# A change to a kernel

A Trainium2 kernel in Tile. Each change is traced through the code before it is run; then its result is given, and at the end why.

## The inputs

From the reference program:

~~~python
D_MODEL = 1024
BATCH = 1
SEQ = 256
DEPTH = 1
ATTN_HEAD_DIM = 64
ATTN_Q_HEADS = 16
ATTN_KV_HEADS = 2
ATTN_GROUP = ATTN_Q_HEADS // ATTN_KV_HEADS
ATTN_WIDTH = ATTN_Q_HEADS * ATTN_HEAD_DIM
ATTN_KV_WIDTH = ATTN_KV_HEADS * ATTN_HEAD_DIM
WINDOW = 128
ATTN_BLOCK = 128
HGRN_EXPAND = 128
HGRN_HEADS = D_MODEL // HGRN_EXPAND
HGRN_K = HGRN_EXPAND
HGRN_V = D_MODEL // HGRN_HEADS
HGRN_KEY_WIDTH = HGRN_HEADS * HGRN_K
HGRN_WIDTH = HGRN_HEADS * HGRN_V
CHUNK = 64
FFN_HIDDEN = -(-(8 * D_MODEL) // (3 * 256)) * 256
EPS = 1e-6
NEG_INF = -1e30
IN_SPLITS = (ATTN_WIDTH, ATTN_KV_WIDTH, ATTN_KV_WIDTH,
             HGRN_KEY_WIDTH, HGRN_KEY_WIDTH, HGRN_WIDTH, HGRN_WIDTH,
             D_MODEL, D_MODEL)
IN_WIDTH = sum(IN_SPLITS)
D_MIX = D_MODEL
SSD_WIDTH = D_MIX // 2
ATTN_WIDTH_2 = D_MIX - SSD_WIDTH
SSD_HEAD_DIM = 64
SSD_HEADS = SSD_WIDTH // SSD_HEAD_DIM
SSD_GROUPS = 2
SSD_HPG = SSD_HEADS // SSD_GROUPS
SSD_STATE = 128
SSD_CONV = 4
SSD_CHUNK = CHUNK
def setup_inputs(seed=0):
    out = dict(first_inputs(seed))
    for name, value in second_inputs(seed + 1).items():
        if name != "x":
            out[name + "_2"] = value
    return out
def setup_inputs(seed=0):
    import zlib
    import numpy as np
    out = dict(_drawn_inputs(seed))
    spreads = {}
    factors = {'b_in': 5.032,
     'attn_sinks': 8.0,
     'hgrn_lb_logits': 8.0,
     'hgrn_norm_g': 3.268,
     'norm_mix_w_2': 2.731,
     'ssd_conv_b_2': 8.0,
     'ssd_norm_w_2': 3.632,
     'norm_ffn_w_2': 3.052,
     'd_skip_2': 21.665}
    for name, (base, spread) in spreads.items():
        noise = np.random.default_rng([zlib.crc32(name.encode()), seed]).standard_normal(out[name].shape)
        drawn = base * np.exp(spread * noise) if base else spread * noise
        out[name] = __import__('jax').numpy.asarray(drawn.astype(out[name].dtype))
    for name, factor in factors.items():
        out[name] = (out[name] * factor).astype(out[name].dtype)
    return out
~~~

## The kernel

This version passes the check below. Parts that the changes do not touch are left out, as marked.

~~~python
from collections import defaultdict
import heapq
import einops
import numpy as np
import concourse.bass as bass
import concourse.tile as tile
from concourse import mybir
F32 = mybir.dt.float32
F32R = mybir.dt.float32r
U8 = mybir.dt.uint8
AF = mybir.ActivationFunctionType
ALU = mybir.AluOpType
P = 128
S = 256
D = 1024
KD = D // P
FF = 2816
NFF = FF // P
EPS = 1e-6
RAW = 1040
NRAW, NW, NT2 = 5, 5, 17
T_AQ, T_AK, T_HQ, T_HF, T_HG, T_GA, T_GB = 0, 8, 10, 18, 34, 42, 50
VEC = [
# ... lines 24 to 28 left out
VOFF = {}
# ... lines 30 to 33 left out
NV = _o
ROW = [("sinks", 16), ("dt_bias", 8), ("a_log", 8), ("b_v", 1152), ("c", 1024)]
NR0 = 32
ROFF = {}
_o = 0
# ... lines 39 to 41 left out
NR = _o
NCST = 128 + 128 + 384 + 128
OPT = dict(
# ... lines 45 to 49 left out
LAT = {
# ... lines 51 to 53 left out
TABLE = {AF.Exp: 6, AF.Ln: 6, AF.Sigmoid: 2, AF.Silu: 18}
SET6 = "natural_log_exp_and_others"
PARTS = [list(range(6)), [6, 7]]
class VTile:
    def __init__(self, name, shape, dtype, pool, tag, bufs):
        self.name, self.shape, self.dtype, self.pool, self.tag, self.bufs = name, shape, dtype, pool, tag, bufs
        self.psum = pool == "psum"
        self.real = None
        self.writes, self.reads = [], []
        self.left = 0
        self.live = False
        self.seq = 0
class Ref:
    __slots__ = ("t", "chain", "p0", "p1", "ids")
    def __init__(self, t, chain, p0, p1, ids):
        self.t, self.chain, self.p0, self.p1, self.ids = t, chain, p0, p1, ids
    def __getitem__(self, idx):
        if not isinstance(idx, tuple):
            idx = (idx,)
        a, b = idx[0].start or 0, idx[0].stop
        b = self.p1 - self.p0 if b is None else b
        return Ref(self.t, self.chain + (("i", idx),), self.p0 + a, self.p0 + b, self.ids[(slice(None),) + idx[1:]])
    def rearrange(self, pat, **kw):
        return Ref(self.t, self.chain + (("r", pat, kw),), self.p0, self.p1, einops.rearrange(self.ids, pat, **kw))
    def to_broadcast(self, shape):
        return Ref(self.t, self.chain + (("b", shape),), self.p0, self.p1, self.ids)
    def bitcast(self, dt):
        return Ref(self.t, self.chain + (("c", dt),), self.p0, self.p1, self.ids)
    @property
    def n(self):
        return self.ids.size
    def region(self):
        if self.t.psum:
            return (0, P, 0, 1 << 30)
        return (self.p0, self.p1, int(self.ids.min()), int(self.ids.max()) + 1)
    def real(self):
        x = self.t.real
        for c in self.chain:
            if c[0] == "i":
                x = x[c[1]]
            elif c[0] == "r":
                x = x.rearrange(c[1], **c[2])
            elif c[0] == "b":
                x = x.to_broadcast(c[1])
            else:
                x = x.bitcast(c[1])
        return x
def _real(x):
    return x.real() if isinstance(x, Ref) else x
def _hit(a, b):
    return a[0] < b[1] and b[0] < a[1] and a[2] < b[3] and b[2] < a[3]
class Op:
    __slots__ = ("i", "eng", "dur", "fn", "deps", "succ", "tiles", "key", "table", "ndep", "ready", "start", "end", "nbytes", "cnt", "alts")
class Program:
    def __init__(self, tc):
        self.tc, self.nc = tc, tc.nc
        self.ops = []
        self.T = 0.0
        self.keyfn = None
        self.tags = {}
        self.seqs = defaultdict(int)
    def tile(self, shape, dtype, tag, name, bufs=1, pool="sb"):
        t = VTile(name, list(shape), dtype, pool, tag, bufs)
        assert self.tags.setdefault((pool, tag), bufs) == bufs, (tag, bufs)
        t.seq = self.seqs[pool, tag]
        self.seqs[pool, tag] += 1
        ids = np.arange(int(np.prod(shape[1:])), dtype=np.int32).reshape([1] + list(shape[1:]))
        return Ref(t, (), 0, shape[0], ids)
    def op(self, eng, dur, fn, reads, writes, table=None, key=None, nbytes=0):
        o = Op()
        o.i, o.eng, o.dur, o.fn, o.table, o.nbytes = len(self.ops), eng, dur, fn, table, nbytes
        o.cnt = 1
        o.alts = {eng: (dur, fn, table)}
        deps = set()
        tiles = {}
# ... lines 129 to 135 left out
        for r in writes:
# ... lines 137 to 141 left out
            for j, w in r.t.reads:
                if _hit(g, w):
                    deps.add(j)
            cov = lambda w: g[0] <= w[0] and w[1] <= g[1] and g[2] <= w[2] and w[3] <= g[3]
            r.t.writes = [(j, w) for j, w in r.t.writes if not cov(w)]
            r.t.reads = [(j, w) for j, w in r.t.reads if not cov(w)]
# ... lines 148 to 155 left out
        o.key = key
        if eng == "PE":
            self.T += dur / 1e3
        self.ops.append(o)
        return o
    def act(self, out, in_, func, bias=None, scale=None, accum_out=None, key=None):
        nap = sum(isinstance(x, Ref) for x in (bias, scale))
        dur = out.n * 0.8333 + (51 if in_.t.psum else 93) + 93 * nap + (93 if accum_out is not None else 0)
        reads = [in_] + [x for x in (bias, scale) if isinstance(x, Ref)]
        writes = [out] + ([accum_out] if accum_out is not None else [])
        def fn():
            kw = {}
            if bias is not None:
                kw["bias"] = _real(bias)
            if scale is not None:
                kw["scale"] = _real(scale)
            if accum_out is not None:
                kw["accum_out"] = accum_out.real()
            self.nc.scalar.activation(out.real(), in_.real(), func, **kw)
        return self.op("ACT", dur, fn, reads, writes, TABLE.get(func), key)
    def either(self, out, in_, scale=None, bias=None, func=AF.Copy, key=None):
        o = self.act(out, in_, func, bias=bias, scale=scale, key=key)
        nap = sum(isinstance(x, Ref) for x in (bias, scale))
        dur = out.n * (1.0417 if in_.t.psum else 0.5208) + 68 + 61 * nap
        def f():
            v = self.nc.vector
            if scale is None and bias is None:
                v.tensor_copy(out.real(), in_.real())
            elif bias is None:
                v.tensor_scalar(out=out.real(), in0=in_.real(), scalar1=_real(scale), scalar2=None, op0=ALU.mult)
            elif scale is None:
                v.tensor_scalar(out=out.real(), in0=in_.real(), scalar1=_real(bias), scalar2=None, op0=ALU.add)
            else:
                v.tensor_scalar(out=out.real(), in0=in_.real(), scalar1=_real(scale), scalar2=_real(bias), op0=ALU.mult, op1=ALU.add)
        o.alts["DVE"] = (dur, f, None)
        return o
    def square(self, out, in_, accum_out=None, key=None):
        o = self.act(out, in_, AF.Square, accum_out=accum_out, key=key)
        def f():
            if accum_out is None:
                self.nc.vector.tensor_tensor(out=out.real(), in0=in_.real(), in1=in_.real(), op=ALU.mult)
            else:
                self.nc.vector.scalar_tensor_tensor(
                    out=out.real(), in0=in_.real(), scalar=1.0, in1=in_.real(), op0=ALU.mult, op1=ALU.mult,
                    accum_out=accum_out.real())
        if not in_.t.psum:
            o.alts["DVE"] = (out.n * 1.0417 + 68, f, None)
        return o
    def tt(self, out, in0, in1, op, key=None):
        f = lambda: self.nc.vector.tensor_tensor(out=out.real(), in0=in0.real(), in1=in1.real(), op=op)
        return self.op("DVE", out.n * 1.0417 + 68, f, [in0, in1], [out], key=key)
    def stt(self, out, in0, scalar, in1, op0, op1, accum_out=None, key=None):
        def f():
            kw = {} if accum_out is None else {"accum_out": accum_out.real()}
            self.nc.vector.scalar_tensor_tensor(
                out=out.real(), in0=in0.real(), scalar=_real(scalar), in1=in1.real(), op0=op0, op1=op1, **kw)
        reads = [in0, in1] + ([scalar] if isinstance(scalar, Ref) else [])
        writes = [out] + ([accum_out] if accum_out is not None else [])
        dur = out.n * 1.0417 + 68 + (61 if isinstance(scalar, Ref) else 0)
        return self.op("DVE", dur, f, reads, writes, key=key)
    def ts(self, out, in0, s1, s2, op0, op1=None, key=None):
        def f():
            kw = {} if op1 is None else {"op1": op1}
            self.nc.vector.tensor_scalar(out=out.real(), in0=in0.real(), scalar1=_real(s1), scalar2=_real(s2), op0=op0, **kw)
        sc = [s for s in (s1, s2) if isinstance(s, Ref)]
        dur = out.n * (1.0417 if in0.t.psum else 0.5208) + 68 + 61 * len(sc)
        return self.op("DVE", dur, f, [in0] + sc, [out], key=key)
    def vec(self, dur, fn, reads, writes, key=None):
        return self.op("DVE", dur, fn, reads, writes, key=key)
    def mm(self, out, lhsT, rhs, start, stop, key=None):
        fast = lhsT.t.dtype == F32R
        dur = rhs.n * (0.4167 if fast else 1.6667) + 1
        f = lambda: self.nc.tensor.matmul(out.real(), lhsT.real(), rhs.real(), start=start, stop=stop)
        return self.op("PE", dur, f, [lhsT, rhs], [out], key=key)
    def group(self, calls, key=None):
        dur = sum(c[2].n * 0.4167 + 1 for c in calls)
        def f():
            for out, a, b, start, stop in calls:
                self.nc.tensor.matmul(out.real(), a.real(), b.real(), start=start, stop=stop)
        o = self.op("PE", dur, f, [x for c in calls for x in (c[1], c[2])], [calls[0][0]], key=key)
        o.cnt = len(calls)
        return o
    def batch(self, calls, key=None):
        dur = sum(c[2].n * 1.6667 + 1 for c in calls)
        def f():
            for out, a, b, start, stop in calls:
                self.nc.tensor.matmul(out.real(), a.real(), b.real(), start=start, stop=stop)
        return self.op("PE", dur, f, [x for c in calls for x in (c[1], c[2])], [c[0] for c in calls], key=key)
    def tr(self, out, in_, ident, key=None):
        f = lambda: self.nc.tensor.transpose(out.real(), in_.real(), ident.real())
        return self.op("PE", 107, f, [in_, ident], [out], key=key)
    def dma(self, out, src, nbytes, key=None, eng="SP"):
        reads = [src] if isinstance(src, Ref) else []
        writes = [out] if isinstance(out, Ref) else []
        f = lambda: {"SP": self.nc.sync, "ACT": self.nc.scalar}[eng].dma_start(out=_real(out), in_=_real(src))
        return self.op(eng, 475, f, reads, writes, key=self.T if key is None else key, nbytes=nbytes)
    def schedule(self):
        ops = self.ops
# ... lines 254 to 262 left out
        for o in ops:
            for t in o.tiles:
                left[id(t)] = t.left
                t.live = False
                t.avail = 0.0
        cand = {e: {} for e in ("PE", "ACT", "DVE", "SP", "POOL")}
        def enter(o):
            for e in o.alts:
                cand[e][o.i] = o
# ... lines 272 to 280 left out
        def gate(o):
            g = 0.0
            need = None
            for t in o.tiles:
                if not t.live:
                    k = (t.pool, t.tag)
                    if t.bufs == 1 and t.seq != nxt[k]:
                        return None
                    need = need or defaultdict(int)
# ... lines 290 to 300 left out
        while n_done < len(ops):
# ... lines 302 to 304 left out
            for e, c in cand.items():
# ... lines 306 to 308 left out
                for o in c.values():
# ... lines 310 to 314 left out
                    tb = o.alts[e][2]
                    if tb is not None and tb != table and o.key > cur + ahead:
                        held = True
                        continue
                    r = max(o.ready[e], g, fe)
                    s = o.key
                    if tb is not None and tb != table:
                        s += tp
                    if e != o.eng:
                        z = cur > OPT["split"]
                        if free[o.eng] <= r + (altw if z else OPT["altw1"]) or o.key + (altp if z else OPT["altp1"]) > cur:
                            continue
                    lst.append((s, o.i, r, o))
                    if dmin is None or r < dmin:
                        dmin = r
                if dmin is not None and (best is None or dmin < best[0]):
                    best = (dmin, e, lst)
            if best is None:
                if held and ahead < 1e8:
                    ahead = 1e9
                    continue
# ... lines 336 to 340 left out
            pick = a
            if e != "SP":
                later = [x for x in lst if dmin + 1e-6 < x[2] <= dmin + la and x[2] < dmin + a[3].alts[e][0]]
                if later:
                    b = min(later)
                    if b[0] < a[0] - (b[2] - dmin) / 1e3 * law:
                        pick = b
            _, _, st, o = pick
            o.eng = e
            o.dur, o.fn, o.table = o.alts[e]
            if o.table is not None and o.table != table:
                st = max(st, free[e] + 1283)
                table = o.table
# ... lines 354 to 367 left out
            for x in o.alts:
                del cand[x][o.i]
            if o.cnt > 1 and e == "PE":
                cur = max(cur, o.key)
            order.append(o)
# ... lines 373 to 378 left out
            for j in o.succ:
                x = ops[j]
                x.ndep -= 1
                for xe in x.ready:
                    lat = 0 if e == "SP" else LAT.get((e, xe), 130)
                    x.ready[xe] = max(x.ready[xe], o.end + lat)
                if x.ndep == 0:
                    enter(x)
        self.time = max(o.end for o in ops)
        order.sort(key=lambda o: (o.start, o.i))
        return order
    def emit(self, order, pools):
        nc = self.nc
        table = None
        with self.tc.manual_schedule():
            for o in order:
                for t in o.tiles:
                    if t.real is None:
                        t.real = pools[t.pool].tile(t.shape, t.dtype, tag=t.tag, name=t.name, bufs=t.bufs)
                if o.eng == "ACT" and o.table is not None and o.table != table:
                    table = o.table
                    if table == 6:
                        nc.scalar.preload_act_table_set(SET6)
                o.fn()
def record(pr, d):
    act, either, square, tt, stt, ts, mm, tr, dma, vec = pr.act, pr.either, pr.square, pr.tt, pr.stt, pr.ts, pr.mm, pr.tr, pr.dma, pr.vec
    nc = pr.nc
    ALL = slice(None)
    def big(tag, name, dtype=F32, shape=None):
        return pr.tile(shape or [P, KD, S], dtype, tag, name)
    def t2(shape, name):
        return pr.tile(shape, F32, "t2", name, NT2)
    def bank(shape=None):
        return pr.tile(shape or [P, 512], F32, "ps", "ps", 8, "psum")
    def bank2():
        return bank([P, 2, S])
    def pair(tag, name):
        return big(tag + "h", name + "h", F32R), big(tag + "l", name + "l", F32R)
    def pair_sh(tag, name, m0):
        x = big(tag + "h", name + "h", F32R, [P, KD, S + 2]), big(tag + "l", name + "l", F32R, [P, KD, S + 2])
        sh = mod[:, m0:m0 + 8].rearrange("p (k o) -> p k o", o=1).to_broadcast([P, KD, 2])
        act(x[0][:, :, S:S + 2], sh, AF.Copy)
        tt(x[1][:, :, S:S + 2], sh, x[0][:, :, S:S + 2].bitcast(F32), ALU.subtract)
        return x
    def hl_of(t):
        return lambda k: (t[0][:, k, :], t[1][:, k, :])
    def memset(t, val):
        pr.op("POOL", 300, lambda: nc.gpsimd.memset(t.real(), val), [], [t], key=-1.0)
    cst_t = pr.tile([P, NCST], F32, "cst", "cst_t")
    vec_t = pr.tile([P, NV], F32, "vec", "vec_t")
    row_t = pr.tile([P, NR0], F32, "row", "row_t")
    bv_t = big("ml", "bv_t", shape=[P, 1152])
    crow = pr.tile([P, D], F32, "crow", "crow")
    mod = pr.tile([P, 48], F32, "mod", "mod")
    fac = pr.tile([P, 2, 8], F32, "fac", "fac")
    g1e = pr.tile([P, 8], F32, "g1e", "g1e")
    lbt = pr.tile([P, 4, 8], F32, "lbt", "lbt")
    nbf = pr.tile([P, 8], F32, "nbf", "nbf")
    bq = pr.tile([P, 8], F32, "bq", "bq")
    nsink = pr.tile([P, 16], F32, "nsink", "nsink")
    cmask_t = pr.tile([P, 2, P], U8, "cmask", "cmask_t")
    ones = {}
    for nm, v in (("d", 1.0 / D), ("s", 1.0 / 512), ("1", 1.0)):
        ones[nm] = pr.tile([P, P], F32, "ones" + nm, "ones_" + nm)
        memset(ones[nm], v)
    eps = pr.tile([P, 1], F32, "eps", "eps")
    memset(eps, EPS)
    rc0 = pr.tile([P, 1], F32, "rc0", "rc0")
    eps2 = pr.tile([P, 1], F32, "eps2", "eps2")
    memset(eps2, EPS * EPS)
    keep = pr.tile([P, 512], F32, "keep", "keep")
    memset(keep, 1.0)
    memset(keep.rearrange("p (c l) -> p c l", l=64)[:, :, 0:1], 0.0)
    aTs = []
    for i in range(2):
        t = pr.tile([P, 2, 2, P], F32, f"aT{i}", f"aT{i}")
        memset(t, 0.0)
        aTs.append(t)
    ident, utri = cst_t[:, 0:128], cst_t[:, 128:256]
    amask, smask = cst_t[:, 256:640], cst_t[:, 640:768]
    lb, omlb = lbt[:, 0], lbt[:, 1]
    def V(name, i=0, n=1):
        o, w = VOFF[name]
        return vec_t[:, o + i:o + i + n]
    def R(name):
        o, w = ROFF[name]
        return row_t[:, o:o + w]
    def wload(src, n):
        T = pr.T
        raw = pr.tile([P, RAW], F32, "raw", "raw", NRAW)
        dma(raw[:, :n], src, n * 512, key=T - 30)
        wh = pr.tile([P, RAW], F32R, "wh", "wh", NW)
        wl = pr.tile([P, RAW], F32R, "wl", "wl", NW)
        either(wh[:, :n], raw[:, :n], key=T - OPT["lead"])
        tt(wl[:, :n], raw[:, :n], wh[:, :n].bitcast(F32), ALU.subtract, key=T - OPT["lead"])
        return wh, wl
    def mm3(ps, w, i, hl, k, first, last):
        hi, lo = hl(k)
        a, b = w[0][:, i * P:(i + 1) * P], w[1][:, i * P:(i + 1) * P]
        pr.group([(ps, a, hi, first, False), (ps, a, lo, False, False), (ps, b, hi, False, last)])
    def gemm(ps, src, hl, nk=KD):
        for k0 in range(0, nk, 8):
            n = min(8, nk - k0)
            w = wload(src[:, k0:k0 + n, :], n * P)
            for i in range(n):
                mm3(ps, w, i, hl, k0 + i, k0 + i == 0, k0 + i == nk - 1)
    def gemm_multi(ws, pss, hl, parts):
        order = [k for p in parts for k in p]
        for part in parts:
            for j in range(len(pss)):
                for k in part:
                    mm3(pss[j], ws[j], k, hl, k, k == order[0], k == order[-1])
    def split(hi, lo, src):
        either(hi, src)
        tt(lo, src, hi.bitcast(F32), ALU.subtract)
    def rsq(out, x, bias=None):
        act(out, x, AF.Ln, bias=(eps if bias is None else bias)[:, 0:1])
        act(out, out, AF.Exp, scale=-0.5)
    class Stats:
        def __init__(self, n, w=None, tail=True):
            self.n, self.w, self.f, self.tail = n, w, 0, tail
            self.acc = [pr.tile([P, S], F32, f"acc{i}", f"acc{i}") for i in range(1 if w is None else 2)]
        def add(self, src):
            f = self.f
            self.f += 1
            if f == self.n - 1 and self.tail:
                self.last = pr.tile([P, S], F32, "sql", "sql")
                square(self.last, src)
                return
            if f == 0:
                square(self.acc[0], src)
                if self.w is not None:
                    ts(self.acc[1], self.acc[0], self.w(f), None, ALU.mult)
                return
            sq = pr.tile([P, S], F32, "sq", "sq", 2)
            square(sq, src)
            tt(self.acc[0], self.acc[0], sq, ALU.add)
            if self.w is not None:
                stt(self.acc[1], sq, self.w(f), self.acc[1], ALU.mult, ALU.add)
        def parts(self, which=0):
            return [self.acc[which]] + ([self.last] if self.tail else [])
        def rows(self, ones, which=0, bias=None):
            ps = bank()
            parts = self.parts(which)
            for i, a in enumerate(parts):
                mm(ps[:, :S], ones, a, i == 0, i == len(parts) - 1)
            r = pr.tile([P, S], F32, f"r{which}", "r")
            rsq(r, ps[:, :S], bias)
            return r
        def cols(self, ones):
            ps = bank()
            parts = self.parts()
            for t in range(2):
                for i, a in enumerate(parts):
                    mm(ps[:, 2 * t:2 * t + 2], a[:, t * P:(t + 1) * P], ones[:, 0:2], i == 0, i == len(parts) - 1)
            r = pr.tile([P, 4], F32, "rc", "rc")
            rsq(r, ps[:, 0:4])
            return r
    def scaled(u, src, g, f):
        either(u[0][:, f, :S], src[:, f, :], g(f))
        stt(u[1][:, f, :S], src[:, f, :], g(f), u[0][:, f, :S].bitcast(F32), ALU.mult, ALU.subtract)
    def normed(u, src, g, r, sh=None, n=KD):
        for f in range(n):
            t = pr.tile([P, S], F32, "un", "un", 3)
            stt(t, src[:, f, :], g(f), r, ALU.mult, ALU.mult)
            if sh is None:
                split(u[0][:, f, :], u[1][:, f, :], t)
            else:
                either(u[0][:, f, :], t, bias=sh(f), func=AF.Identity)
                stt(u[1][:, f, :], t, sh(f), u[0][:, f, :].bitcast(F32), ALU.add, ALU.subtract)
    n_ada = [0]
    def ada(n, off=0.0):
        for _ in range(n):
            i = n_ada[0]
            if i >= 48:
                return
            n_ada[0] += 1
            raw = pr.tile([P, RAW], F32, "raw", "raw", NRAW)
            dma(raw[:, :D], d["wada"][i], D * 512, key=pr.T - 30)
            stt(raw[:, :D], raw[:, :D], 1.0, crow, ALU.mult, ALU.mult, accum_out=mod[:, i:i + 1], key=pr.T + off)
    class Chain:
        def __init__(self, name):
            self.base = pr.T + OPT["o_" + name]
            self.sp = OPT["s_" + name]
            self.i = 0
        def __enter__(self):
            pr.keyfn = self.key
            return self
        def __exit__(self, *a):
            pr.keyfn = None
        def key(self, o):
            self.i += 1
            return self.base + self.sp * self.i
    def attn_pair(q, krows, vcols, bias, init, sink, yh, yl):
        xs = [t2([P, 384], "ax") for _ in range(2)]
        st = pr.tile([P, 2, 8], F32, "ast", "ast", 3)
        pss = [bank() for _ in range(2)]
        rows = [slice(64 * e, 64 * e + 64) for e in range(2)]
        pr.batch([(pss[e][:, lo:lo + n], q[rows[e], 128 - lo // 2:256 - lo // 2], krows(e)[rows[e], 0:n], True, True)
                  for lo, n in ((0, 256), (256, 128)) for e in range(2)])
        for e in range(2):
            x, ps, b = xs[e], pss[e], bias(e)
            for i, (lo, hi) in enumerate(((0, 256), (256, 384))):
                def f(x=x, ps=ps, lo=lo, hi=hi, b=b, i=i, e=e):
                    nc.vector.tensor_tensor_reduce(
                        out=x[:, lo:hi].real(), in0=ps[:, lo:hi].real(), in1=b[i].real(), op0=ALU.add, op1=ALU.min,
                        scale=-1.0, scalar=_real(init(e)), accum_out=st[:, e, i:i + 1].real())
                rd = [ps[:, lo:hi], b[i]] + ([init(e)] if isinstance(init(e), Ref) else [])
                vec((hi - lo) * 1.0417 + 137, f, rd, [x[:, lo:hi], st[:, e, i:i + 1]]).cnt = 2
            for i, (lo, hi) in enumerate(((0, 256), (256, 384))):
                act(x[:, lo:hi], x[:, lo:hi], AF.Exp, bias=st[:, e, i:i + 1], scale=-1.0, accum_out=st[:, e, 2 + i:3 + i])
        if sink is not None:
            tt(st[:, :, 4:6], st[:, :, 0:2], sink.to_broadcast([P, 2, 2]), ALU.add)
            act(st[:, :, 4:6], st[:, :, 4:6], AF.Exp)
            tt(st[:, :, 2:4], st[:, :, 2:4], st[:, :, 4:6], ALU.add)
        vec(94, lambda: nc.vector.reciprocal(out=st[:, :, 6:8].real(), in_=st[:, :, 2:4].real()), [st[:, :, 2:4]], [st[:, :, 6:8]])
        pts = []
        for e in range(2):
            x = xs[e]
            either(x[:, 0:256], x[:, 0:256], st[:, e, 6:7])
            either(x[:, 256:384], x[:, 256:384], st[:, e, 7:8])
            ps = bank()
            tr(ps[:, 0:128], x[:, 256:384], ident)
            tr(ps[:, 128:256], x[:, 0:128], ident)
            tr(ps[:, 256:384], x[:, 128:256], ident)
            pt = t2([P, 384], "apt")
            either(pt, ps[:, 0:384])
            pts.append(pt)
        y = bank()
        pr.batch([(y[rows[e], 0:256], vcols(e, 0), pts[e][:, 0:256], True, False) for e in range(2)]
                 + [(y[rows[e], 128:256], vcols(e, 1), pts[e][:, 256:384], False, True) for e in range(2)])
        either(yh, y[:, :S])
        tt(yl, y[:, :S], yh.bitcast(F32), ALU.subtract)
    h = big("h", "h")
    dma(h[:, 0:1, :], d["xT"][:, 0:1, :], 256 * 512, key=-101, eng="ACT")
    dma(vec_t[:, 0:8], d["vec"][:, 0:8], 8 * 512, key=-100, eng="ACT")
    warm = bank()
    for _ in range(8):
        mm(warm[:, 0:128], ones["1"], ones["1"], True, True, key=-100)
    xg = pair("yh", "xg1")
    vtok = pr.tile([P, 2, 1152], F32, "vtok", "vtok")
    st1 = Stats(KD, tail=False)
    gmix = lambda f: V("norm_mix_g", f)
    w3 = []
    for c in range(4):
        for a in ((2 * c, 2 * c + 1), (2 * c + 1, 2 * c + 2)):
            if a[0] > 0:
                dma(h[:, a[0]:a[1], :], d["xT"][:, a[0]:a[1], :], (a[1] - a[0]) * 256 * 512, key=-90 + a[0] / 2)
        if c == 3:
            dma(vec_t[:, 8:], d["vec"][:, 8:], (NV - 8) * 512, key=-90 + c + 0.6)
        for f in (2 * c, 2 * c + 1):
            if f == 0:
                ts(xg[0][:, 0, :S], h[:, 0, :], gmix(0), None, ALU.mult, key=-99)
                stt(xg[1][:, 0, :S], h[:, 0, :], gmix(0), xg[0][:, 0, :S].bitcast(F32), ALU.mult, ALU.subtract, key=-90)
            else:
                scaled(xg, h, gmix, f)
    for f in range(KD):
        st1.add(h[:, f, :])
    def v_part(n, first):
        pv = [[bank() for _ in range(2)] for _ in range(n)]
        per = 2 // n
        for c in range(KD // per):
            T = pr.T
            raw = pr.tile([P, RAW], F32, "raw", "raw", NRAW)
            wh = pr.tile([P, RAW], F32R, "wh", "wh", NW)
            wl = pr.tile([P, RAW], F32R, "wl", "wl", NW)
            begin = first and c == 0
            for i, cs in enumerate((slice(0, 384), slice(384, 768)) if begin else (slice(0, 768),)):
                m = cs.stop - cs.start
                dma(raw[:, cs], d["wv"][c if first else KD + c, :, cs], m * 512,
                    key=-90 + c / 2 - 0.25 - begin * (1 - i / 10) if first else T - 30)
                if begin:
                    act(wh[:, cs], raw[:, cs], AF.Copy, key=-99 + i)
                else:
                    either(wh[:, cs], raw[:, cs], key=T - OPT["lead"])
                tt(wl[:, cs], raw[:, cs], wh[:, cs].bitcast(F32), ALU.subtract, key=(-98 + i) if begin else T - OPT["lead"])
            for k2 in range(per):
                k = per * c + k2
                for t in range(n):
                    cols = slice((k2 + t) * 384, (k2 + t + 1) * 384)
                    a, b = wh[:, cols], wl[:, cols]
                    if begin:
                        tok = [slice(0, P), slice(P, S)]
                        for x, w in ((0, a), (0, b), (1, a)):
                            for i in range(2):
                                pr.group([(pv[t][i][:, :384], xg[x][:, 0, tok[i]], w, x == 0 and w is a, False)])
                        continue
                    for i in range(2):
                        hi, lo = xg[0][:, k, i * P:(i + 1) * P], xg[1][:, k, i * P:(i + 1) * P]
                        o = pv[t][i][:, :384]
                        pr.group([(o, hi, a, k == 0, False), (o, hi, b, False, False), (o, lo, a, False, k == 7)])
        return pv
    def v_evac(t3, pv):
        for i in range(2):
            sl = slice(t3 * 384, (t3 + 1) * 384)
            stt(vtok[:, i, sl], pv[i][:, :384], rc[:, 2 * i:2 * i + 1], bv_t[:, sl], ALU.mult, ALU.add)
    pv = v_part(2, True)
    rc = st1.cols(ones["d"])
    r = st1.rows(ones["d"])
    dma(bv_t, d["rows"][0:1, NR0:NR0 + 1152].to_broadcast([P, 1152]), 1152 * 512, key=-8)
    ts(nbf, V("b_in", T_HF, 8), -1.0, None, ALU.mult)
    ts(bq, V("b_in", T_AQ, 8), 0.125, None, ALU.mult)
    for t in range(2):
        v_evac(t, pv[t])
    u = pair("u", "u1")
    pv = v_part(1, False)
    with Chain("n1"):
        normed(u, h, gmix, r)
    v_evac(2, pv[0])
    hl = hl_of(u)
    A_all = big("yhh", "A_all", shape=[P, 4, 2, S])
    K_all = big("yhl", "K_all", shape=[P, 4, 2, S])
    Q_all = big("ml", "Q_all", shape=[P, 4, 2, S])
    on = big("mh", "on")
    wi = d["wi"]
    dma(cst_t, d["cst"], NCST * 512, key=-5)
    dma(row_t, d["rows"][0:1, 0:NR0].to_broadcast([P, NR0]), NR0 * 512, key=-4)
    for i in range(2):
        vec(135, lambda i=i: nc.vector.tensor_copy(cmask_t[:, i, :].real(), utri.real()), [utri], [cmask_t[:, i, :]])
    tt(lbt[:, 3], V("lb1", 0, 8), V("lb0", 0, 8), ALU.subtract)
    ts(nsink, R("sinks"), -1.0, None, ALU.mult)
    def hgrn_units(p, hl, r=None):
        fb, qb = bank2(), bank2()
        for j in range(2):
            gemm(fb[:, j, :], wi[T_HF + 2 * p + j], hl)
        for j in range(2):
            gemm(qb[:, j, :], wi[T_HQ + 2 * p + j], hl)
        if p == 0:
            act(lb, lbt[:, 3], AF.Sigmoid, scale=-1.0)
            act(omlb, lbt[:, 3], AF.Sigmoid)
        if r is not None:
            fr, qr = t2([P, 2, S], "fr"), t2([P, 2, S], "qr")
            for x, ps in ((fr, fb), (qr, qb)):
                for j in range(2):
                    tt(x[:, j, :], ps[:, j, :], r, ALU.mult)
            fb, qb = fr, qr
        return p, fb, qb
    def hgrn_gates(p, fb, qb):
        for j in range(2):
            f = 2 * p + j
            act(A_all[:, p, j, :], fb[:, j, :], AF.Sigmoid, bias=V("b_in", T_HF + f))
            act(K_all[:, p, j, :], fb[:, j, :], AF.Sigmoid, bias=nbf[:, f:f + 1], scale=-1.0)
        for j in range(2):
            f = 2 * p + j
            act(Q_all[:, p, j, :], qb[:, j, :], AF.Sigmoid, bias=V("b_in", T_HQ + f))
            stt(Q_all[:, p, j, :], qb[:, j, :], V("b_in", T_HQ + f), Q_all[:, p, j, :], ALU.add, ALU.mult)
    def hgrn_pair(p):
        ch = "p h (c l) -> p (h c) l"
        A, K, Q = A_all[:, p], K_all[:, p], Q_all[:, p]
        flat = "p h s -> p (h s)"
        for j in range(2):
            f = 2 * p + j
            act(A[:, j, :], A[:, j, :], AF.Ln, bias=lb[:, f:f + 1], scale=omlb[:, f:f + 1])
        B = A
        Bf = B.rearrange(flat)
        vec(2 * (512 * 1.0417 + 34), lambda: nc.vector.tensor_tensor_scan(
            out=Bf.real(), data0=keep.real(), data1=Bf.real(), initial=0.0, op0=ALU.mult, op1=ALU.add),
            [keep, Bf], [Bf])
        Dm, E2, D4 = t2([P, 2, S], "hD"), t2([P, 2, S], "hE2"), t2([P, 2, S], "hD4")
        Bc, Dc = B.rearrange(ch, l=64), Dm.rearrange(ch, l=64)
        tt(Dc, Bc, Bc[:, :, 31:32].to_broadcast([P, 8, 64]), ALU.subtract)
        c3 = lambda x: x.rearrange("p h (c l) -> p h c l", l=64)[:, :, 0:3]
        tt(c3(D4), c3(B)[:, :, :, 63:64].to_broadcast([P, 2, 3, 64]), c3(B), ALU.subtract)
        act(E2, Dm, AF.Exp, scale=-1.0)
        act(Dm, Dm, AF.Exp)
        act(c3(D4), c3(D4), AF.Exp)
        act(B, B, AF.Exp)
        tt(Dm, Dm, Q, ALU.mult)
        for j in range(2):
            f = 2 * p + j
            stt(E2[:, j, :], K[:, j, :], omlb[:, f:f + 1], E2[:, j, :], ALU.mult, ALU.mult)
        for j in range(2):
            f = 2 * p + j
            stt(D4[:, j, 0:192], K[:, j, 0:192], omlb[:, f:f + 1], D4[:, j, 0:192], ALU.mult, ALU.mult)
        tt(Q, B, Q, ALU.mult)
        aT = aTs[p % 2]
        ps = bank([P, 2, 2, P])
        ji = [(j, i, i * P) for j in range(2) for i in range(2)]
        pr.batch([(ps[:, j, i, :], E2[:, j, o:o + P], Dm[:, j, o:o + P], True, True) for j, i, o in ji])
        pr.batch([(ps[0:64, j, i, 64:128], D4[:, j, o:o + 64], Q[:, j, o + 64:o + P], True, True) for j, i, o in ji])
        for j in range(2):
            vec(335, lambda j=j, ps=ps: nc.vector.copy_predicated(aT[:, j].real(), cmask_t.real(), ps[:, j].real()),
                [cmask_t, ps[:, j], aT[:, j]], [aT[:, j]])
        for j in range(2):
            either(D4[:, j, 0:64], D4[:, j, 0:64], B[:, j, 127:128])
            either(Q[:, j, 192:256], Q[:, j, 192:256], B[:, j, 191:192])
        KT, ST = t2([P, 2, P], "hKT"), t2([P, 2, P], "hST")
        ps = bank([P, 4, P])
        for j in range(2):
            tr(ps[:, j, :], D4[:, j, 0:128], ident)
        either(KT, ps[:, 0:2])
        def vh(j, i):
            f = 2 * p + j
            return vtok[:, i, 128 + f * P:128 + (f + 1) * P]
        ps = bank([P, 4, P])
        for j in range(2):
            mm(ps[:, j, :], KT[:, j, :], vh(j, 0), True, True)
        either(ST, ps[:, 0:2])
        o = bank([P, 2, 2, P])
        for j in range(2):
            mm(o[:, j, 0, :], aT[:, j, 0, :], vh(j, 0), True, True)
            mm(o[:, j, 1, :], aT[:, j, 1, :], vh(j, 1), True, False)
            mm(o[:, j, 1, :], Q[:, j, 128:256], ST[:, j], False, True)
        ot, hs = t2([P, 2, 2, P], "hO"), pr.tile([P, 8], F32, "hs", "hs", 2)
        for j in range(2):
            for i in range(2):
                square(ot[:, j, i, :], o[:, j, i, :], hs[:, 2 * j + i:2 * j + i + 1])
        act(hs[:, 4:8], hs[:, 0:4], AF.Ln, bias=eps[:, 0:1], scale=1.0 / 128)
        act(hs[:, 4:8], hs[:, 4:8], AF.Exp, scale=-0.5)
        for j in range(2):
            for i in range(2):
                either(ot[:, j, i, :], o[:, j, i, :], hs[:, 4 + 2 * j + i:5 + 2 * j + i])
        ps = bank([P, 2, 2, P])
        for j in range(2):
            for i in range(2):
                tr(ps[:, j, i, :], ot[:, j, i, :], ident)
        for j in range(2):
            f = 2 * p + j
            either(on[:, f, :], ps[:, j].rearrange("p i t -> p (i t)"), V("hgrn_norm_g", f))
    yA = pair("ya", "ya")
    def keys():
        kb = bank2()
        gemm(kb[:, 0, :], wi[T_AK], hl)
        either(kraw, kb[:, 0, :], bias=V("b_in", T_AK), func=AF.Identity)
        for g in range(2):
            for e in range(2):
                dma(kd[64 * e:64 * e + 64, g, :], kraw[64 * g:64 * g + 64, :], 64 * 1024, key=pr.T - 30)
    kraw = t2([P, S], "kraw")
    kd = t2([P, 2, S], "kd")
    def attn1_unit(j):
        qb = bank2()
        gemm(qb[:, 0, :], wi[T_AQ + j], hl)
        q = t2([P, S], "aq")
        either(q, qb[:, 0, :], 0.125, bq[:, j:j + 1], AF.Identity)
        g = j // 4
        so = ROFF["sinks"][0] + 2 * j
        with Chain("a1"):
            attn_pair(
                q, lambda e: kd[:, g, :], lambda e, i: vtok[:, i, 64 * g:64 * g + 64],
                lambda e: (amask[:, 0:256], amask[:, 256:384]),
                lambda e: nsink[:, 2 * j + e:2 * j + e + 1],
                row_t[:, so:so + 2].rearrange("p (a b) -> p a b", b=1),
                yA[0][:, j, :], yA[1][:, j, :],
            )
    for p in range(4):
        hgrn_gates(*(hgrn_units(p, hl_of(xg), r) if p == 0 else hgrn_units(p, hl)))
        with Chain("h"):
            hgrn_pair(p)
        if p == 0:
            keys()
        attn1_unit(2 * p)
        attn1_unit(2 * p + 1)
    hgs = []
    for p in range(4):
        sg = t2([P, 2, S], "hg")
        b = bank2()
        for j in range(2):
            gemm(b[:, j, :], wi[T_HG + 2 * p + j], hl)
        for j in range(2):
            act(sg[:, j, :], b[:, j, :], AF.Sigmoid, bias=V("b_in", T_HG + 2 * p + j))
        hgs.append(sg)
    dma(crow, d["rows"][0:1, NR - 1024:NR].to_broadcast([P, D]), D * 512, key=pr.T - 40)
    act(crow, crow, AF.Silu)
    hA = hl_of(yA)
    ma = Q_all.rearrange("p a b s -> p (a b) s")
    for f in range(8):
        b = bank2()
        gemm(b[:, 0, :], wi[T_GA + f], hl)
        ada(1, OPT["ada"])
        gemm(b[:, 1, :], d["wba"][f], hA)
        sg = pr.tile([P, S], F32, "un", "sga", 3)
        act(sg, b[:, 0, :], AF.Sigmoid, bias=V("b_in", T_GA + f))
        tt(ma[:, f, :], b[:, 1, :], sg, ALU.mult)
    yH = pair("yh", "yh")
    for p in range(4):
        f2 = slice(2 * p, 2 * p + 2)
        sg = hgs[p]
        tt(sg, sg, on[:, f2, :], ALU.mult)
        split(yH[0][:, f2, :], yH[1][:, f2, :], sg)
    mg = pair("ya", "mg")
    hH, hM = hl_of(yH), hl_of(mg)
    for f in range(8):
        b = bank2()
        gemm(b[:, 0, :], wi[T_GB + f], hl)
        ada(1, OPT["ada"])
        gemm(b[:, 1, :], d["wbh"][f], hH)
        m = pr.tile([P, S], F32, "un", "sgb", 3)
        act(m, b[:, 0, :], AF.Sigmoid, bias=V("b_in", T_GB + f))
        tt(m, b[:, 1, :], m, ALU.mult)
        tt(m, m, ma[:, f, :], ALU.add)
        split(mg[0][:, f, :], mg[1][:, f, :], m)
    xg = pair("yh", "xg2")
    st2 = Stats(KD, tail=False)
    gffn = lambda f: V("norm_ffn_g", f)
    for f in range(KD):
        b = bank2()
        gemm(b[:, 0, :], d["wo"][f], hM)
        tt(h[:, f, :], b[:, 0, :], h[:, f, :], ALU.add)
        scaled(xg, h, gffn, f)
        st2.add(h[:, f, :])
    def ztiles(name, tags):
        zh = [big(t + "h", f"{name}h{i}", F32R) for i, t in enumerate(tags)]
        zl = [big(t + "l", f"{name}l{i}", F32R) for i, t in enumerate(tags)]
        return zh, zl
# ... lines 883 to 886 left out
    with Chain("r"):
        r = st2.rows(ones["d"])
    u = pair("u", "uf1")
    with Chain("n3"):
# ... lines 891 to 940 left out
    NG = 4
    def conv(f, src):
        t = xbc[:, f, :]
        either(t, src, V("cw3", f), V("conv_b", f), AF.Identity)
        for dd in (1, 2, 3):
            stt(t[:, dd:], src[:, :S - dd], V(f"cw{3 - dd}", f), t[:, dd:], ALU.mult, ALU.add)
        act(t, t, AF.Silu)
    def deferred(src, xg, stats, which, bias):
# ... lines 949 to 951 left out
        with Chain("r"):
            r = stats.rows(ones["d"], which, bias)
        outs = []
        for p in pss:
            c = pr.tile([P, 2], F32, "shc", "shc", 4)
            x = t2([P, S], "xin")
            vec(71, lambda c=c, p=p: nc.vector.tensor_copy(c.real(), p[:, S:S + 2].real()), [p[:, S:S + 2]], [c])
            tt(x, p[:, :S], r, ALU.mult)
            either(x, x, bias=c[:, 0:1], func=AF.Identity)
# ... lines 961 to 967 left out
    for f in range(NG):
        conv(f, src[f])
    r1 = st3.rows(ones["d"])
    x1 = pr.tile([P, KD, S], F32, "vtok", "x1")
    for f in range(NG, 8):
# ... lines 973 to 980 left out
    def gates():
        for p in range(2):
            b = bank2()
            for j in range(2):
                gemm(b[:, j, :], w2[2 * p + j], hl)
            act(sz[:, 2 * p:2 * p + 2, :], b, AF.Silu)
    tz = big("yhh", "tz")
    dma(tz, d["toep"], 2048 * 512)
    vec(541, lambda: nc.vector.memset(tz[0:64, :, 192:256].real(), -1e30), [], [tz[0:64, :, 192:256]])
    v2 = [t2([P, 512], "v2") for _ in range(2)]
    dts = pr.tile([P, 7, 16], F32, "dts", "dts")
# ... lines 992 to 1008 left out
    h8 = lambda a: a.rearrange("p (h d) -> p h d", d=64)
    b8 = lambda a: a.rearrange("p (h d) -> p h d", d=1).to_broadcast([P, 8, 64])
    def ssd():
        av = pr.tile([P, 8], F32, "av", "av")
# ... lines 1013 to 1016 left out
        ts(t3, tb, 2.0, None, ALU.add)
        vec(170, lambda: nc.vector.reciprocal(out=t3.real(), in_=t3.real()), [t3], [t3])
        tt(tb, tb, t3, ALU.mult)
        tt(t3, tb, tb, ALU.mult)
# ... lines 1021 to 1025 left out
        stt(dt, t1, 0.0, t4, ALU.max, ALU.add)
        tt(two(adt), two(dt), av.rearrange("p (i h) -> p i h", i=1).to_broadcast([P, 2, 8]), ALU.mult)
        ps = bank()
        mm(ps[:, 0:16], utri, adt, True, True)
        mm(ps[:, 16:24], ones["1"], adt[:, 0:8], True, True)
        vec(81, lambda ps=ps: nc.vector.tensor_copy(acs.real(), ps[:, 0:16].real()), [ps[:, 0:16]], [acs])
        tt(t1[:, 0:8], ps[:, 16:24], acs[:, 0:8], ALU.subtract)
        ps = bank()
        mm(ps[0:16, 0:128], adt, utri, True, True)
        arow = pr.tile([16, P], F32, "arow", "arow")
        either(arow, ps[0:16, 0:128])
        adr = pr.tile([1, 16, P], F32, "adr", "adr", 1, "dram")
        dma(adr.rearrange("o h t -> (o h) t"), arow, 16 * 512)
        abc = [t2([P, 4, P], "abc") for _ in range(4)]
        for n in range(4):
            dma(abc[n], adr[:, 4 * n:4 * n + 4].to_broadcast([P, 4, P]), 512 * 512)
        act(t1[:, 0:8], t1[:, 0:8], AF.Exp)
        X = [t2([P, 512], "X") for _ in range(2)]
# ... lines 1044 to 1062 left out
        for i in range(2):
# ... lines 1064 to 1066 left out
            cb = pr.tile([P, 2, P], F32, "un", "cb", 3)
            either(cb, cbp[:, 0:2, :])
            for g in range(2):
                rb = abc[2 * i + g]
                m = m_all[:, i, g]
                if i == 1:
                    ce = ce_all[:, g]
                    act(ce, rb, AF.Exp)
                    tt(ce, ce, CT[:, g:g + 1, P:S].to_broadcast([P, 4, P]), ALU.mult)
                for e in range(4):
                    hh = 8 * i + 4 * g + e
                    stt(m[:, e, :], rb[:, e, :], acs[:, hh:hh + 1], smask, ALU.subtract, ALU.add)
                act(m, m, AF.Exp)
                tt(m, m, cb[:, g:g + 1, :].to_broadcast([P, 4, P]), ALU.mult)
        for f in range(4):
            y = bank()
# ... lines 1083 to 1094 left out
    def ssd_out():
        st = Stats(4)
        for p in range(2):
            f2 = slice(2 * p, 2 * p + 2)
            tt(ys[:, f2, :], ys[:, f2, :], sz[:, f2, :], ALU.mult)
            st.add(ys[:, 2 * p, :])
            st.add(ys[:, 2 * p + 1, :])
        r = st.rows(ones["s"])
        for f in range(4):
            t = pr.tile([P, S], F32, "un", "un", 3)
            stt(t, ys[:, f, :], V("ssd_norm_w", f), r, ALU.mult, ALU.mult)
            split(y2[0][:, f, :], y2[1][:, f, :], t)
# ... lines 1107 to 1176 left out
    with Chain("f"):
        r = st5.rows(ones["d"])
    r1s = r.rearrange("p (f s) -> p f s", f=1)
    for f0, f1 in ((0, 1), (1, 2), (2, 4), (4, 6), (6, 8)):
        tt(ot[:, f0:f1, :], x1[:, f0:f1, :], r1s.to_broadcast([P, f1 - f0, S]), ALU.mult)
        dma(d["out"][:, f0:f1, :], ot[:, f0:f1, :], (f1 - f0) * 256 * 512, key=1e9)
def tile_two_blocks(tc, *args):
    d = dict(zip(_INS + ["out"], args))
    pr = Program(tc)
    record(pr, d)
    order = pr.schedule()
    with tc.tile_pool(name="sb", bufs=1) as sb, tc.tile_pool(name="psum", bufs=8, space=bass.MemoryType.PSUM) as ps, \
            tc.tile_pool(name="dram", bufs=1, space=bass.MemoryType.DRAM) as dr:
        pr.emit(order, {"sb": sb, "psum": ps, "dram": dr})
def _pack(w):
    k, f = w.shape
    return w.reshape(k // P, P, f // P, P).transpose(2, 1, 0, 3)
def _cols(v):
    return v.reshape(-1, P).T
def _consts():
    i = np.arange(P)
    up = i[:, None] <= i[None, :]
    neg = np.float32(-1e30)
    z = np.float32(0.0)
    am = np.concatenate([
        np.where(i[None, :] > i[:, None], z, neg),
        np.where(i[None, :] <= i[:, None], z, neg),
        np.where(i[None, :] <= i[:, None], z, neg),
    ], axis=1)
    return np.concatenate([np.eye(P), up, am, np.where(up, z, neg)], axis=1).astype(np.float32)
def _layout(inp):
    a = {k: np.asarray(v) for k, v in inp.items()}
    x = a["x"][0]
    vec = {
        "norm_mix_g": a["norm_mix_g"][0], "b_in": a["b_in"][0], "lb0": a["hgrn_lb_logits"][0],
        "lb1": a["hgrn_lb_logits"][1], "hgrn_norm_g": a["hgrn_norm_g"][0], "norm_ffn_g": a["norm_ffn_g"][0],
# ... lines 1213 to 1217 left out
    for i in range(4):
        vec[f"cw{i}"] = a["ssd_conv_w_2"][0, i]
    for i in range(3):
        vec[f"fw{i}"] = a["ffn_conv_w_2"][0, i]
    row = {
        "b_v": np.concatenate([a["b_in"][0, 1152:1280], a["b_in"][0, 3328:4352]]), "sinks": a["attn_sinks"][0],
# ... lines 1224 to 1234 left out
    return {
        "xT": x.T.reshape(KD, P, S).transpose(1, 0, 2),
        "vec": np.concatenate([_cols(vec[n]) for n, _ in VEC], axis=1),
        "rows": np.concatenate([row[n] for n, _ in ROW])[None],
        "cst": _consts(),
        "wi": _pack(w_in),
# ... lines 1241 to 1251 left out
_INS = ["xT", "vec", "rows", "cst", "wi", "wv", "wba", "wbh", "wo", "wg", "wu", "wd", "wada", "w2", "w2v",
        "toep", "wo2", "wup", "wd2"]
def kernel(**inputs):
# ... lines 1255 to 1262 left out
    for name in _INS:
        a = _np.ascontiguousarray(laid[name])
        arrays[f"in_{name}_dram"] = a
        args.append(nc.dram_tensor(f"in_{name}_dram", a.shape, _mybir.dt.from_np(a.dtype), kind="ExternalInput").ap())
    args.append(nc.dram_tensor("out_0_dram", (P, KD, S), _mybir.dt.float32, kind="ExternalOutput").ap())
# ... lines 1268 to 1273 left out
~~~

## The check

Each version is built for the chip and then run in the instruction-level simulator with its race detector on. The run must end, and the outputs must be finite and agree with the reference within bounds. A version can fail by a data race, a semaphore race, a deadlock, NaN or inf, wrong values, a read of memory that it has not written, or a refusal by the build. The simulator fills memory that was never written with NaN and refuses most reads of bytes that still belong to an earlier tile. Tile gives a tile its slot at its first write; tiles of one tag take their slots in the order in which the code first writes them, while other ready work may be reordered; a deadlock over slots is found when the kernel is built.

## Change 1, to the kernel above

~~~diff
--- before.py
+++ after.py
@@ -610,8 +610,8 @@
         either(yh, y[:, :S])
         tt(yl, y[:, :S], yh.bitcast(F32), ALU.subtract)
     h = big("h", "h")
-    dma(h[:, 0:1, :], d["xT"][:, 0:1, :], 256 * 512, key=-101, eng="ACT")
-    dma(vec_t[:, 0:8], d["vec"][:, 0:8], 8 * 512, key=-100, eng="ACT")
+    dma(vec_t[:, 0:8], d["vec"][:, 0:8], 8 * 512, key=-99.5, eng="ACT")
+    dma(h[:, 0:1, :], d["xT"][:, 0:1, :], 256 * 512, key=-101)
     warm = bank()
     for _ in range(8):
         mm(warm[:, 0:128], ones["1"], ones["1"], True, True, key=-100)
@@ -646,7 +646,7 @@
             for i, cs in enumerate((slice(0, 384), slice(384, 768)) if begin else (slice(0, 768),)):
                 m = cs.stop - cs.start
                 dma(raw[:, cs], d["wv"][c if first else KD + c, :, cs], m * 512,
-                    key=-90 + c / 2 - 0.25 - begin * (1 - i / 10) if first else T - 30)
+                    key=-100 + i if begin else -90 + c / 2 + 0.25 if first else T - 30, eng="ACT" if begin and i == 0 else "SP")
                 if begin:
                     act(wh[:, cs], raw[:, cs], AF.Copy, key=-99 + i)
                 else:
@@ -675,7 +675,7 @@
     pv = v_part(2, True)
     rc = st1.cols(ones["d"])
     r = st1.rows(ones["d"])
-    dma(bv_t, d["rows"][0:1, NR0:NR0 + 1152].to_broadcast([P, 1152]), 1152 * 512, key=-8)
+    dma(bv_t, d["rows"][0:1, NR0:NR0 + 1152].to_broadcast([P, 1152]), 1152 * 512, key=-6)
     ts(nbf, V("b_in", T_HF, 8), -1.0, None, ALU.mult)
     ts(bq, V("b_in", T_AQ, 8), 0.125, None, ALU.mult)
     for t in range(2):
~~~

### Trace

1. The hunks, in the diff's order.
- Hunk 1: the load of `vec_t[:, 0:8]` stays on ACT, its key goes from -100 to -99.5, and it is now recorded first. The load of `h[:, 0:1, :]` keeps key -101 and moves from ACT to SP.
- Hunk 2: the weight loads into `raw[:, cs]` (tag "raw", `NRAW` = 5) in `v_part` get new keys, and one moves from SP to ACT.
- Hunk 3: the load of `bv_t` (tag "ml") goes from key -8 to -6.
- No shape, index, tag, PSUM bank or explicit semaphore is edited.

2. Is the moved `h` load legal? `dma` defaults to `eng="SP"`, which maps to `self.nc.sync`. It is a plain float32 copy DRAM to SBUF, 128 partitions by 256 elements, with no cast. The Trainium skill, "DMA: Bandwidth & Descriptors", states that plain copies may issue from SP or ACT, both HWDGE.

3. Does swapping the two lines drop a dependency? They write different tiles, `vec_t` and `h`, and read only DRAM. The first reader, `ts(xg[0][:, 0, :S], h[:, 0, :], gmix(0), None, ALU.mult, key=-99)`, is recorded after both. `gmix(0)` is `V("norm_mix_g", 0)`, unchanged. In `schedule` an op with dependencies becomes a candidate only at `if x.ndep == 0: enter(x)`, so a key ranks ready ops and cannot lift a reader over its writer. The `ts` at -99 waits for the load at -99.5.

4. The conditional expression in hunk 2 parses as `(-100 + i) if begin else ((-90 + c/2 + 0.25) if first else T - 30)`.
- `v_part(2, True)`: `per` = 1, c = 0..7.
- c=0, i=0: columns 0:384, key -100, ACT.
- c=0, i=1: columns 384:768, key -99, SP.
- c=1: key -89.25. c=4: key -87.75. c=7: key -86.25. All SP, columns 0:768.
- `v_part(1, False)`: `per` = 2, c = 0..3, `begin` false, key `T - 30`, SP, as before.
- `i` is bound by `enumerate`, and `eng` is a parameter of `dma`.

5. One `raw` tile is now filled from two queues; do the writes overlap? Columns 0:384 and 384:768 are bytes 0..1535 and 1536..3071 of each partition, so they are disjoint. The readers `act(wh[:, cs], raw[:, cs], AF.Copy, ...)` and `tt(wl[:, cs], raw[:, cs], ...)` read the same `cs` as their own load. Completion order between the two DMAs is not needed, since Tile emits each reader's wait from the tile's access history.

6. Neighbours on ACT. Before: `h` load, `vec_t` load, Copy. After: `raw` load (-100), `vec_t` load (-99.5), Copy (-99), Copy (-98). Can the ACT-issued load block on a slot that a later ACT instruction frees? It belongs to the first "raw" tile recorded, so all 5 slots are empty. The Copy at -99 waits on a DMA issued earlier on ACT, and the Copy at -98 on an SP load that has no prior wait. No cycle forms there.

7. Neighbours on SP. By key: `h0` (-101), raw0b (-99), `h1` (-89.5), raw1 (-89.25), `h2` (-89), raw2 (-88.75), `h3`, raw3, `h4` (-88), raw4 (-87.75), `h5` (-87.5), raw5 (-87.25), `h6` (-87), raw6 (-86.75), `h7` (-86.5), `vec_t[:, 8:]` (-86.4), raw7 (-86.25). raw5 is the first to need a freed slot. Releasing raw0 takes the two Copies and two `tt`, which depend only on raw0's loads and the first `wh`/`wl` slots. Releasing raw1 and raw2 likewise needs `wh`/`wl` slots 1 and 2, free under `NW` = 5. `wh` of c=5 needs the c=0 matmuls, which read `xg[x][:, 0]`, fed by `h0` and `vec_t[:, 0:8]`. Every `h_k` precedes raw_k, so no release hangs on a load queued behind a blocked one.

8. Emission order. `order.sort(key=lambda o: (o.start, o.i))` sorts by modelled start. A successor's `ready` is at least `o.end + lat`, so a writer's start precedes its reader's. The slot counting in `gate` and the start-time bookkeeping in `schedule` are left out and are not guessed at.

9. Hunk 3: can `bv_t` lose its slot order? Tag "ml" has `bufs` = 1, and `bv_t` is its first tile (seq 0), with `Q_all` later. `if t.bufs == 1 and t.seq != nxt[k]: return None` holds `Q_all` back until its turn. The reader `stt(vtok[:, i, sl], ..., bv_t[:, sl], ...)` in `v_evac` is recorded after the load and depends on it. Key -6 is still ahead of `cst_t` at -5, and source and bytes are unchanged.

10. Weighing. Only priorities and two queue assignments move; the arithmetic and accumulation flags are the same, and the PSUM writes to each `pv` bank stay chained per tile. The riskiest new access is the ACT-issued write of `raw[:, 0:384]` beside the SP write of `raw[:, 384:768]`, closed by `slice(0, 384), slice(384, 768)` and readers on the same `cs`. The residual possibility is a slot deadlock from a shifted schedule later in the kernel, with none traced. The version should pass.

Verdict before the run: it passes the check (chance of passing: 91 in 100).

### Result

The version passed the check. It also gave the right result on a Trainium2 chip.

## Why change 1 passed

A near version read memory that it had not written, or went out of bounds:

~~~text
RuntimeError: Attempt to read data for sbuf tensor vec_t_105 (id: 19) accessed memory that's uninitialized
~~~

From that version to this one:

~~~diff
--- before.py
+++ after.py
@@ -611,4 +611,5 @@
         tt(yl, y[:, :S], yh.bitcast(F32), ALU.subtract)
     h = big("h", "h")
+    dma(vec_t[:, 0:8], d["vec"][:, 0:8], 8 * 512, key=-99.5, eng="ACT")
     dma(h[:, 0:1, :], d["xT"][:, 0:1, :], 256 * 512, key=-101)
     warm = bank()
@@ -647,6 +648,4 @@
                 dma(raw[:, cs], d["wv"][c if first else KD + c, :, cs], m * 512,
                     key=-100 + i if begin else -90 + c / 2 + 0.25 if first else T - 30, eng="ACT" if begin and i == 0 else "SP")
-                if begin and i == 0:
-                    dma(vec_t[:, 0:8], d["vec"][:, 0:8], 8 * 512, key=-99.5, eng="ACT")
                 if begin:
                     act(wh[:, cs], raw[:, cs], AF.Copy, key=-99 + i)
~~~

The exposed line is the moved load `dma(vec_t[:, 0:8], d["vec"][:, 0:8], ...)`. The deciding rule comes from the code. `Program.op` forms dependencies from the accesses already recorded on a tile, so a load's place in `record`, not its key, makes it the producer. `schedule` admits an op that has dependencies only at `if x.ndep == 0: enter(x)`.

Here the load is recorded before `ts(xg[0][:, 0, :S], h[:, 0, :], gmix(0), None, ALU.mult, key=-99)`, its `stt`, and `scaled` for f = 1 to 7. `VOFF` is left out, but f = 0 to 5 are recorded before `vec_t[:, 8:]` is loaded, so they lie in columns 0:8.

The near version has the same call, with the same key -99.5 and engine ACT, inside `v_part`, after all those readers. Those for f = 0 to 5, at least, then have no recorded writer. The printed loop `for j, w in r.t.reads: if _hit(g, w): deps.add(j)` makes the load wait for them instead, so it is emitted after them. The message reports an uninitialized read of `vec_t_105`. It names no instruction; the first offender is likely the `ts` at key -99.

The two loads into `raw` are safe because `slice(0, 384), slice(384, 768)` are disjoint and each reader uses its own load's `cs`.

The trace in hindsight. Step 3 decided it: the first reader "is recorded after both" loads, which is exactly the property the near version lost. Step 10 ranked the split write of `raw` as riskiest, while the near version's failure points to the recording position of the `vec_t[:, 0:8]` load. Step 3 rested on the left-out read-dependency lines of `op` and on the unprinted `VOFF`. Steps 7 to 9 rested on left-out parts of `gate` and `schedule`, and step 7's order is by key only. The result settles step 10's open doubt: the shifted schedule built without a slot deadlock and ran right, on the chip too.

To carry over. When a load is moved in a kernel that records ops and derives dependencies from recording order, check that the call still stands in the code before every reader of those columns. An earlier priority key does not make a later-recorded load the producer.
